# A change to a kernel

A Trainium2 kernel in raw Bass. Each change is traced through the code before it is run; then its result is given, and at the end why.

## The inputs

From the reference program:

~~~python
D_MODEL = 1024
BATCH = 1
SEQ = 512
DEPTH = 1
CHUNK = 64
HEAD_DIM = 64
N_HEADS_SB = 4
N_HEADS_CH = 8
CONV_CH = 256
CONV_WIDTH = 3
N_PREV_CHUNKS = 8
BAND = (N_PREV_CHUNKS + 1) * CHUNK
REL_CLIP = 128
Q_BLOCK = 128
D_SB = N_HEADS_SB * HEAD_DIM
D_CH = N_HEADS_CH * HEAD_DIM
D_MIX = D_SB + D_CH + CONV_CH
D_IN = 3 * D_SB + 3 * D_CH + 3 * CONV_CH
N_OUT_GROUPS = D_MIX // HEAD_DIM
D_FF = ((8 * D_MODEL // 3 + 255) // 256) * 256
EPS = 1e-6
CONV_CH_2 = D_MODEL
CONV_WIDTH_2 = 31
N_Q_HEADS = 16
N_KV_HEADS = 2
GROUP = N_Q_HEADS // N_KV_HEADS
ATTN_W = N_Q_HEADS * HEAD_DIM
KV_W = N_KV_HEADS * HEAD_DIM
WINDOW = 128
BLOCK = 128
ROPE_THETA = 10000.0
PEER_HEADS = 8
N_KEYS = 128
N_EXPERTS = N_KEYS * N_KEYS
PEER_DKEY = 256
PEER_DHALF = PEER_DKEY // 2
PEER_TOPK = 16
PEER_CHUNK = 128
IN_COLS = 2 * CONV_CH_2 + ATTN_W + 2 * KV_W + 2 * D_MODEL
NEG = -1e30
_drawn_inputs = setup_inputs
def setup_inputs(seed=0):
    out = dict(first_inputs(seed))
    for name, value in second_inputs(seed + 1).items():
        if name != "x":
            out[name + "_2"] = value
    return out
def setup_inputs(seed=0):
    import zlib
    import numpy as np
    out = dict(_drawn_inputs(seed))
    spreads = {}
    factors = {'q_norm_w': 4.404,
     'k_norm_w': 5.506,
     'out_norm_w': 3.567,
     'ffn_norm_w': 4.873,
     'norm1_g_2': 8.0,
     'b_in_2': 8.0,
     'conv_b_2': 64.0,
     'conv_ln_g_2': 64.0,
     'conv_ln_b_2': 64.0,
     'attn_sinks_2': 200.0,
     'norm2_g_2': 64.0,
     'final_g_2': 23.037}
    for name, (base, spread) in spreads.items():
        noise = np.random.default_rng([zlib.crc32(name.encode()), seed]).standard_normal(out[name].shape)
        drawn = base * np.exp(spread * noise) if base else spread * noise
        out[name] = __import__('jax').numpy.asarray(drawn.astype(out[name].dtype))
    for name, factor in factors.items():
        out[name] = (out[name] * factor).astype(out[name].dtype)
    return out
~~~

## The kernel

This version passes the check below. Parts that the changes do not touch are left out, as marked.

~~~python
from contextlib import ExitStack
import concourse.bass as bass
import numpy as np
from concourse import mybir
F32 = mybir.dt.float32
F32R = mybir.dt.float32r
F16 = mybir.dt.float16
I32 = mybir.dt.int32
U32 = mybir.dt.uint32
ALU = mybir.AluOpType
ACT = mybir.ActivationFunctionType
AX_X = mybir.AxisListType.X
P = 128
S = 512
D = 1024
KD = D // P
NT = S // P
EPS = 1e-6
HD = 64
SCALE = HD ** -0.5
# ... lines 21 to 27 left out
VAL, GATE, Q2, K2, V2, GCONV, GATTN = 0, 8, 16, 24, 25, 26, 34
Z2_TILES = 42
TAPS = 31
SWA_PAIRS = 8
# ... lines 32 to 61 left out
ORDER2 = [z + c for i in range(4) for z in (VAL + 2 * i, GATE + 2 * i) for c in range(2)]
ORDER2 += [K2, V2] + [Q2 + i for i in range(SWA_PAIRS)] + [GCONV + i for i in range(16)]
assert sorted(ORDER2) == list(range(Z2_TILES))
SWA_STEPS = SWA_PAIRS * NT
BEATS = SWA_STEPS + 3
BEAT_TILE0 = 22
def beat_place(n):
    chunk = n * (Z2_TILES - BEAT_TILE0) * KD // BEATS
    return BEAT_TILE0 + chunk // KD, chunk % KD
# ... lines 71 to 80 left out
GATE_SCALE = 2.0 ** 15
# ... lines 82 to 89 left out
SLOTS = [("in1", Z1_TILES // 2), ("out1", 4), ("ffn", FF_TILES), ("down", FF_TILES // 2),
         ("in2", Z2_TILES // 2), ("ao", 4), ("co", 4), ("out2", 4), ("pq", 8)]
# ... lines 92 to 103 left out
VECS = [("attn_norm", 8), ("ffn_norm", 8), ("norm1", 8), ("norm2", 8), ("final", 8), ("out_norm", 8),
        ("qn", 1), ("kn", 1), ("conv", 6), ("b_in", Z2_TILES), ("conv2", TAPS * 8), ("conv2_b", 8),
        ("ln_g", 8), ("ln_b", 8), ("sinks", 16), ("inv", 1), ("eps", 1), ("one", 1)]
# ... lines 107 to 114 left out
RAW_TILES = 6
IN2_BANKS = [1, 2, 0, 3, 4, 5] + [(t + 1) % 3 for t in range(6, Z2_TILES)]
def rolled(eng, n, unroll, body):
    full = n // unroll
    if full > 1:
        with eng.Fori(0, full) as i:
            for r in range(unroll):
                body(i * unroll + r, r)
    elif full == 1:
        for r in range(unroll):
            body(r, r)
    for r in range(n - full * unroll):
        body(full * unroll + r, r)
def build(nc, ins, out):
    with ExitStack() as ctx:
        def sb(name, shape, dt=F32):
            return ctx.enter_context(nc.sbuf_tensor(name, shape, dt))
        sems = {}
        def sem(name):
            if name not in sems:
                sems[name] = ctx.enter_context(nc.semaphore(name))
            return sems[name]
        cst = sb("cst", [P, len(CST), P])
        vec = sb("vec", [P, NVEC])
        ident, mean, iota, blk64, negtri, negone, upper = (cst[:, i, :] for i in range(len(CST)))
        def v(name, i=0, n=1):
            return vec[:, VAT[name] + i:VAT[name] + i + n]
        ps = ctx.enter_context(nc.psum_tensor("ps", [P, 8, S], F32))
        hh = sb("hh", [P, KD, S], F32R)
        hl = sb("hl", [P, KD, S], F32R)
        xT = sb("xT", [P, KD, S])
        raw = sb("raw", [P, 2, 2048])
        wh = sb("wh", [P, 2, 2048], F32R)
        wl = sb("wl", [P, 2, 2048], F32R)
        early = ExitStack()
        def esb(name, shape, dt=F32, stack=None):
            return (stack or early).enter_context(nc.sbuf_tensor(name, shape, dt))
        tmp = esb("tmp", [P, 2, S])
        sqb = esb("sqb", [P, 2, S])
        lnb = esb("lnb", [P, 2, S])
        one = ExitStack()
        z1 = esb("z1", [P, Z1_TILES, S], stack=one)
        yT = esb("yT", [P, KD, S], stack=one)
        bt = esb("bt", [P, 8, S], stack=one)
        spl = yT[:, SB_PAIRS:SB_PAIRS + NT, :]
        vst = esb("vst", [P, 2, NT, P], stack=one)
        ab = esb("ab", [P, NT, S], stack=one)
        cvst0 = esb("cvst0", [P, NT, P], stack=one)
        cstat = esb("cstat", [P, 3, 8], stack=one)
        cvst = (cvst0, vst[:, 0, :, :])
        csc = (z1[:, 0:2, :], z1[:, 2:4, :], ab[:, 0:2, :])
        cpt = z1[:, 4:6, :]
        hn = tmp
        one.close()
        grouped = ExitStack()
        z1_head = esb("z1_head", [P, QB, S], stack=grouped)
        gh = esb("gh", [P, KD, S], F32R, stack=grouped)
        gl = esb("gl", [P, KD, S], F32R, stack=grouped)
        grouped.close()
        ffn = ExitStack()
        hidh = esb("hidh", [P, FF_TILES, S], F32R, stack=ffn)
        hidl = esb("hidl", [P, FF_TILES, S], F32R, stack=ffn)
        sg, hid = sqb, tmp
        ffn.close()
        two = ExitStack()
        z2 = esb("z2", [P, Z2_TILES, S], stack=two)
        csin = esb("csin", [P, 2, S], stack=two)
        msk = esb("msk", [P, 2 * P], stack=two)
        sstat = esb("sstat", [P, 2, 16], stack=two)
        nsink = esb("nsink", [P, 2 * SWA_PAIRS], stack=two)
        kdup = esb("kdup", [P, 2, S], stack=two)
        spr, spt = (x.rearrange("p r (e n) -> p r e n", e=2) for x in (tmp[:, :, :], sqb[:, :, :]))
        swapped = lnb[:, 0, :]
        two.close()
        views = ExitStack()
        z2r = esb("z2r", [P, K2, S], F32R, stack=views)
        z2_rest = esb("z2_rest", [P, Z2_TILES - K2, S], stack=views)
        csinr = esb("csinr", [P, 2, S], F32R, stack=views)
        views.close()
        def u_tile(z):
            return z2[:, z, :]
        def r_tile(z):
            return z2r[:, z, :]
        def y_high(p):
            return csinr[:, p - 6, :] if p >= 6 else z2r[:, VAL + p, :]
        hold = ExitStack()
        ast = esb("ast", [P, 4, S], stack=hold)
        sel = esb("sel", [P, NT, 3, PH * TOPK], stack=hold)
        tab = ExitStack()
        stage = esb("stage", [P, 2, NKEYS, CHUNK_T], stack=tab)
        slot_g = esb("slot_g", [P, S], stack=tab)
        slot_t = esb("slot_t", [P, 4, S], F16, stack=tab)
        oh1 = esb("oh1", [P, 3, TB, NKEYS], F16, stack=tab)
        tab.close()
        lists = ExitStack()
        at = esb("at", [P, 2, 2, S], stack=lists)
        tt = esb("tt", [P, 2, CHUNKS, 2, CHUNK_T], stack=lists)
        gah = esb("gah", [P, 2, 2, S], F32R, stack=lists)
        gal = esb("gal", [P, 2, 2, S], F32R, stack=lists)
        pf = esb("pf", [P, KD, S], stack=lists)
        fsq, fln = at[:, 0, :, :], at[:, 1, :, :]
        lists.close()
        hold.close()
        rout = ExitStack()
        qT = esb("qT", [P, HC, S], stack=rout)
        pq_in = ExitStack()
        qh = esb("qh", [P, KD, S], F32R, stack=pq_in)
        ql = esb("ql", [P, KD, S], F32R, stack=pq_in)
        pq_in.close()
# ... lines 224 to 253 left out
        angles = tmp
# ... lines 255 to 329 left out
        def _(pool):
# ... lines 331 to 333 left out
                pool.wait_ge(sem("w_hi"), g + 1)
                pool.tensor_tensor(wl[:, b, :], raw[:, b, :], wh[:, b, :].bitcast(F32), ALU.subtract
                                   ).then_inc(sem("w_lo"), 1)
            def lows(a, b):
                rolled(pool, b - a, 2, lambda s, r: low(s + a, (a + r) % 2))
            pool.wait_ge(sem("w_lo"), 2 + 2)
            pool.dma_start(bt[:, :, :], ins["rel_tiles"].rearrange("h p m -> p h m")).then_inc(sem("bt_loaded"), 16)
            pool.wait_ge(sem("bt_loaded"), 16)
            pool.memset(bt[0:64, :, 448:512], NEG).then_inc(sem("bt_ready"), 1)
            pool.wait_ge(sem("w_lo"), FIRST["out1"] + 2 + 2)
            lows(FIRST["out1"] + 2, FIRST["ffn"] + 2)
            with pool.Fori(0, FF_TILES // 2) as i:
                for q in range(2):
                    low(i * 2 + (FIRST["ffn"] + 2 + q), q)
                for q in range(2):
                    pool.wait_ge(sem("hid_h"), i * 2 + (q + 1))
                    pool.tensor_tensor(zt(hidl, i * 2 + q), hid[:, q, :], zt(hidh, i * 2 + q).bitcast(F32),
                                       ALU.subtract).then_inc(sem("hid_l"), 1)
            lows(FIRST["down"] + 2, FIRST["in2"])
            pool.memset(msk[:, :], 0.0).then_inc(sem("msk"), 1)
            pool.wait_ge(sem("msk"), 1)
            pool.affine_select(out=msk[:, :], in_=msk[:, :], pattern=[[1, 2 * P]], compare_op=ALU.is_gt, fill=NEG,
                               base=0, channel_multiplier=-1).then_inc(sem("msk"), 1)
            pool.wait_ge(sem("msk"), 2)
            pool.affine_select(out=msk[:, :], in_=msk[:, :], pattern=[[-1, 2 * P]], compare_op=ALU.is_ge, fill=NEG,
                               base=P, channel_multiplier=1).then_inc(sem("msk"), 1)
            pool.wait_ge(sem("w_lo"), FIRST["in2"] + 2 + 2)
            low(FIRST["in2"] + 2, FIRST["in2"] % 2)
            def swap_halves(tile, count):
                pool.wait_ge(sem("ev_in2"), ORDER2.index(tile) + 1)
                if count == 1:
                    pool.wait_ge(sem("rk"), 1)
                elif count > 1:
                    pool.wait_ge(sem("sw_q"), count - 1)
                for to in range(0, P, HD // 2):
                    of = to + HD // 2 if to % HD == 0 else to - HD // 2
                    pool.dma_start(swapped[to:to + HD // 2, :], u_tile(tile)[of:of + HD // 2, :]).then_inc(sem("swap_in"), 16)
            swap_halves(K2, 0)
            for p in range(SWA_PAIRS):
                swap_halves(Q2 + p, p + 1)
            pool.wait_ge(sem("w_lo"), FIRST["co"] + 2 + 2)
            lows(FIRST["co"] + 2, FIRST["out2"] + 2)
            lows(FIRST["out2"] + 2, FIRST["pq"] + 2)
            lows(FIRST["pq"] + 2, N_SLOTS)
            def low_u(s, b):
                pool.wait_ge(sem("w_hi"), s + (U0 + 1))
                pool.tensor_tensor(wl[:, b, :], raw[:, b, :], wh[:, b, :].bitcast(F32), ALU.subtract
                                   ).then_inc(sem("uv_lo"), 1)
            rolled(pool, TAB0 + 1, 2, low_u)
            pool.wait_ge(sem("y_r"), 1)
            pool.wait_ge(sem("y_g"), POOL_TILES)
            for k in range(POOL_TILES):
                pool.tensor_tensor(pf[:, k, :], pf[:, k, :], fln[:, 1, :], ALU.mult).then_inc(sem("y_p"), 1)
        @block.scalar
        def _(act):
            act.dma_start(vec[:, :], ins["vec"]).then_inc(sem("vec_in"), 16)
            def high(g, b):
                act.wait_ge(sem(f"w_raw{b}"), g * 8 + (16 - 8 * b))
                act.wait_ge(sem("w_used"), g + 1)
                act.activation(wh[:, b, :], raw[:, b, :], ACT.Copy).then_inc(sem("w_hi"), 1)
            def x_high(n, k):
                if n:
                    act.wait_ge(sem("x_tile"), 8 * n + k + 1)
                act.activation(x_split(n)[0][:, k, :], xT[:, k, :], ACT.Copy, scale=v(GAINS[n], k)).then_inc(sem("x_h"), 1)
            def x_square(n, k, x=xT, sq=sqb, ready="x_tile", first=None):
                if n:
                    act.wait_ge(sem(ready), (8 * n if first is None else first) + k + 1)
                act.wait_ge(sem("nm_acc"), 7 * n + (max(1, k - 2) if k >= 2 else 0))
                act.activation(sq[:, k % 2, :], x[:, k, :], ACT.Square).then_inc(sem("nm_sq"), 1)
            def tiles_to_x(name, n):
                for s in range(COUNT[name]):
                    x_high(n, 2 * s)
                    x_square(n, 2 * s)
                    if s < COUNT[name] - 1:
                        high(s + (FIRST[name] + 2), (FIRST[name] + s) % 2)
                    x_high(n, 2 * s + 1)
                    x_square(n, 2 * s + 1)
# ... lines 411 to 414 left out
            def rstd(ms, scratch, dst, done, count):
                act.activation(scratch, ms, ACT.Ln, bias=v("eps")).then_inc(sem(done + "_ln"), 1)
                act.wait_ge(sem(done + "_ln"), count)
                act.activation(dst, scratch, ACT.Exp, scale=-0.5).then_inc(sem(done + "_rs"), 1)
# ... lines 419 to 425 left out
            def first_high(sem_in, part):
                c = slice(512 * part, 512 if part == 0 else 2048)
                act.wait_ge(sem(sem_in), 16)
                act.activation(wh[:, 0, c], raw[:, 0, c], ACT.Copy).then_inc(sem("w_hi" if part else "w0_hi"), 1)
# ... lines 430 to 444 left out
            def values_turned(job, count, dst):
                act.wait_ge(sem("tv_mm"), count)
                act.activation(dst, ps[:, 5, :].rearrange("p (t n) -> p t n", t=NT), ACT.Copy).then_inc(sem("b5"), 1)
            def head_square(z):
# ... lines 449 to 452 left out
                act.activation(sqb[:, m % 2, :], z1[:, z, :], ACT.Square).then_inc(sem("hn_sq"), 1)
            def group_square(j):
# ... lines 455 to 462 left out
                act.activation(sqb[:, m % 2, :], yT[:, j, :], ACT.Square).then_inc(sem("hn_sq"), 1)
            def norm_read(m):
# ... lines 465 to 467 left out
                act.activation(hn[:, m % 2, :], ps[:, 5, :], ACT.Ln, bias=v("eps")).then_inc(sem("b5"), 1)
                act.wait_ge(sem("b5"), BANK5.index(m) + 1)
                act.activation(hn[:, m % 2, :], hn[:, m % 2, :], ACT.Exp, scale=-0.5).then_inc(sem("hn_rs"), 1)
            def sb_logs(n):
                for a in range(NT + 2):
# ... lines 473 to 478 left out
                    if 0 <= a - 1 < NT:
                        b, w, i = NT - a, a * P, 4 * n + a
                        act.wait_ge(sem("sb_abs"), i)
                        act.activation(ab[:, b, 0:w], ab[:, b, 0:w], ACT.Exp, scale=-1.0).then_inc(sem("sb_e"), 1)
                    if a >= 2:
                        b, w, i = NT + 1 - a, (a - 1) * P, 4 * n + a - 1
                        act.wait_ge(sem("sb_e"), i)
                        act.activation(ab[:, b, 0:w], ab[:, b, 0:w], ACT.Ln, bias=v("one")).then_inc(sem("sb_l"), 1)
            def sb_weights(n):
                for a in range(NT):
                    b, w, i = NT - 1 - a, (a + 1) * P, 4 * n + a + 1
                    act.wait_ge(sem("sb_cum"), i)
                    act.activation(ab[:, b, 0:w], ps[:, b, 0:w], ACT.Exp).then_inc(sem("sb_w0"), 1)
            def sb_out(p):
                act.wait_ge(sem("sb_pv"), 2 * p + 2)
                act.activation(yT[:, p, :], ps[:, 4, :], ACT.Copy).then_inc(sem("sb_y"), 1)
# ... lines 495 to 518 left out
            def weights(n):
                r, w = n % 3, (n % NT + 1) * P
                act.wait_ge(sem("ch_m"), n + 1)
                for e in range(2):
                    act.activation(csc[r][:, e, 0:w], csc[r][:, e, 0:w], ACT.Exp, bias=cstat[:, r, e:e + 1],
                                   accum_out=cstat[:, r, 2 + e:3 + e]).then_inc(sem("ch_e"), 1)
            def turned_weights(n):
# ... lines 526 to 529 left out
                act.activation(cpt[:, :, 0:w], ps[:, 2:4, 0:w], ACT.Copy).then_inc(sem("ch_pt"), 1)
            def heads_out(p):
                act.wait_ge(sem("ch_o"), NT * p + NT)
                act.activation(yT[:, SB_PAIRS + p, :], ps[:, 4, :], ACT.Copy).then_inc(sem("ch_y"), 1)
            def group_high(j):
                act.wait_ge(sem("hn_ap"), GROUP_NORMS[j] + 1)
                act.activation(gh[:, j, :], yT[:, j, :], ACT.Copy).then_inc(sem("sp_h"), 1)
# ... lines 537 to 564 left out
                    group_high(SPLIT_BEAT[n])
            assert g == FIRST["out1"] + 2
            heads_out(CH_PAIRS - 1)
            group_square(5)
            group_high(4)
            norm_read(14)
            group_square(7)
            group_high(6)
            group_high(5)
            norm_read(15)
            group_high(7)
            tiles_to_x("out1", 1)
            norm(1, 4)
            g0 = FIRST["ffn"]
            act.preload_act_table(ACT.Silu)
            with act.Fori(0, FF_TILES // 2) as i:
                for q in range(2):
                    act.wait_ge(sem("ffn_g"), i * 2 + (q + 3))
                    act.activation(sg[:, q, :], sg[:, q, :], ACT.Silu).then_inc(sem("ffn_s"), 1)
                for q in range(2):
                    high(i * 2 + (g0 + 2 + q), q)
                for q in range(2):
                    act.wait_ge(sem("ffn_u"), i * 2 + (q + 3))
                    act.activation(zt(hidh, i * 2 + q), hid[:, q, :], ACT.Copy).then_inc(sem("hid_h"), 1)
            act.dma_start(angles_in, ins["positions"]).then_inc(sem("pos_loaded"), 16)
            g0 = FIRST["down"]
            rolled(act, COUNT["down"] - 1, 2, lambda s, r: high(s + (g0 + 2), (g0 + r) % 2))
            for k in range(KD):
                x_high(2, k)
            high(FIRST["in2"] + 1, (FIRST["in2"] + 1) % 2)
            act.wait_ge(sem("rp_a"), 1)
            for k in range(KD):
                x_square(2, k)
            ln_exp_tables()
            def exps(n):
                c, st, p = swa_cols(n), sstat[:, n % 2, :], n // NT
                act.wait_ge(sem("sw_m"), 2 * n + 2)
                for e in range(2):
                    act.activation(spr[:, n % 2, e, c:], spr[:, n % 2, e, c:], ACT.Exp, bias=st[:, 2 + e:3 + e], scale=-1.0,
                                   accum_out=st[:, 6 + e:7 + e]).then_inc(sem("sw_e"), 1)
                for e in range(2):
                    act.activation(st[:, 8 + e:9 + e], st[:, 2 + e:3 + e], ACT.Exp, bias=v("sinks", 2 * p + e)
                                   ).then_inc(sem("sw_e"), 1)
            def scaled(n):
                c, st = swa_cols(n), sstat[:, n % 2, :]
                act.wait_ge(sem("sw_r"), n + 1)
                for e in range(2):
                    act.activation(spr[:, n % 2, e, c:], spr[:, n % 2, e, c:], ACT.Copy, scale=st[:, 12 + e:13 + e]
                                   ).then_inc(sem("sw_p"), 1)
            def turned_weights(n):
                b = swa_cols(n) // P
                act.wait_ge(sem("sw_t"), n + 1)
                if n >= 2:
                    act.wait_ge(sem("sw_o"), n - 1)
                act.activation(spt[:, n % 2, :, :].rearrange("p e (b n) -> p e b n", b=2)[:, :, b:, :],
                               ps[:, 5, :].rearrange("p (e b n) -> p e b n", e=2, b=2)[:, :, b:, :], ACT.Copy
                               ).then_inc(sem("sw_pt"), 1)
            def heads_out(p):
                act.wait_ge(sem("sw_o"), NT * p + NT)
                act.activation(u_tile(Q2 + p), ps[:, 6 + p % 2, :], ACT.Copy).then_inc(sem("sw_y"), 1)
                act.wait_ge(sem("sw_y"), p + 1)
                if p < 6:
                    act.wait_ge(sem("cv2_y"), p + 1)
                else:
                    act.wait_ge(sem("sw_q"), SWA_PAIRS)
                act.activation(y_high(p), u_tile(Q2 + p), ACT.Copy).then_inc(sem("at_h"), 1)
            def beat(n):
                if n >= 7 and (n - 7) % NT == 0:
                    heads_out((n - 7) // NT)
                if 0 <= n - 1 < SWA_STEPS:
                    scaled(n - 1)
                if 0 <= n - 2 < SWA_STEPS:
                    turned_weights(n - 2)
                if n < SWA_STEPS:
                    exps(n)
            def in2_out(t):
                z = ORDER2[t]
                if t < RAW_TILES:
                    act.wait_ge(sem("ev_ps"), t + 1)
                else:
                    tile_done(act, "in2", t // 2, t % 2)
                act.activation(u_tile(z), u_tile(z) if t < RAW_TILES else ps[:, IN2_BANKS[t], :],
                               ACT.Sigmoid if GATE <= z < Q2 else ACT.Identity, bias=v("b_in", z)
                               ).then_inc(sem("ev_in2"), 1)
            def scaled_high(k):
# ... lines 650 to 652 left out
                else:
                    tile_done(act, "in2", (RAW_TILES - 1) // 2, 1)
                act.activation(hh[:, k, :], sqb[:, k % 2, :], ACT.Copy).then_inc(sem("xn_h"), 1)
            g0 = FIRST["in2"]
            for t in range(Z2_TILES + 1):
                for n in beats_in(t):
                    beat(n)
                if t == 3:
                    norm(2, 7)
                    act.activation(csin[:, :, :], angles[:, :, :], ACT.Sin).then_inc(sem("rp_s"), 1)
                    act.preload_act_table(ACT.Sigmoid)
                if t == RAW_TILES - 1:
# ... lines 665 to 671 left out
                if t < Z2_TILES and t % 2:
                    high(g0 + t // 2 + 2, (g0 + t // 2) % 2)
                if t and ORDER2[t - 1] == GATE + 7:
                    ln_exp_tables()
                if t and ORDER2[t - 1] == Q2 + 1:
                    act.wait_ge(sem("sw_vt"), 1)
                    act.activation(u_tile(V2), ps[:, 6, :], ACT.Copy).then_inc(sem("sw_v"), 1)
                    act.wait_ge(sem("rk"), 1)
                    for kv in range(2):
                        for e in range(2):
                            act.activation(kdup[HD * e:HD * e + HD, kv, :], z2[HD * kv:HD * kv + HD, K2, :], ACT.Copy
                                           ).then_inc(sem("kd"), 1)
            heads_out(SWA_PAIRS - 1)
# ... lines 685 to 688 left out
            act.wait_ge(sem("ev_in2"), Z2_TILES)
# ... lines 690 to 695 left out
            for j in range(KD):
# ... lines 697 to 699 left out
                act.activation(sqb[:, j % 2, :], u_tile(GATE + j), ACT.Square).then_inc(sem("ln_sq"), 1)
# ... lines 701 to 706 left out
            for j in range(KD):
# ... lines 708 to 710 left out
                act.activation(tmp[:, j % 2, :], u_tile(GATE + j), ACT.Silu, scale=v("ln_g", j), bias=v("ln_b", j)
                               ).then_inc(sem("sp_t"), 1)
                act.wait_ge(sem("sp_t"), SPLIT["ln"] + j + 1)
                act.activation(hh[:, j, :], tmp[:, j % 2, :], ACT.Copy).then_inc(sem("sp_h"), 1)
# ... lines 715 to 718 left out
            for n in range(KD):
                act.wait_ge(sem("sp_t"), SPLIT["mg"] + n + 1)
                act.activation(r_tile(GATE + n), tmp[:, n % 2, :], ACT.Copy).then_inc(sem("sp_h"), 1)
# ... lines 722 to 726 left out
            for s in range(KD):
# ... lines 728 to 731 left out
                act.activation(hh[:, s, :], tmp[:, s % 2, :], ACT.Copy).then_inc(sem("sp_h"), 1)
            for n in range(NT * 4):
                act.wait_ge(sem("sc_mm"), n + 1)
                act.activation(sc[:, n // 4, 4 * (n % 4):4 * (n % 4) + 4, :],
                               ps[:, n % 2, :].rearrange("p (a n) -> p a n", a=4), ACT.Copy
# ... lines 737 to 749 left out
            act.preload_act_table(ACT.Exp)
            act.activation(sel[:, :, 2, :], sel[:, :, 2, :], ACT.Exp).then_inc(sem("gt_e"), 1)
            act.preload_act_table(ACT.Gelu)
            dots_out(TS, 0)
            for a in range(2):
                act.wait_ge(sem("slot_mm"), a + 1)
                act.activation(slot_t[:, a, :], ps[:, a, :], ACT.Copy).then_inc(sem("slot_t"), 1)
            act.wait_ge(sem("slot_mm"), 3)
            act.activation(slot_g[:, :], ps[:, 2, :], ACT.Copy, scale=GATE_SCALE).then_inc(sem("slot_t"), 1)
            act.wait_ge(sem("slot_t"), 3)
            act.activation(slot_t[:, 2, :], slot_g[:, :], ACT.Copy).then_inc(sem("slot_t"), 1)
            dots_out(TS + 1, 1)
            def dots_and_sums(q, i):
                s = TAB0 + 4 * q + i
                act.wait_ge(sem(f"a_out{i % 2}"), 16 * (s // 2 + 1))
                for j in range(2):
# ... lines 766 to 776 left out
                    for a in range(2):
                        act.wait_ge(sem("tab_mm"), 2 * n + a + 1)
                        c = n % PER_CHUNK * TB + 4 * a
                        act.activation(stage[:, q % 2, :, c:c + 4].rearrange("p e c -> p c e"),
                                       ps[:, 2 * j + a, :].rearrange("p (c e) -> p c e", c=4), ACT.Copy,
                                       scale=1.0 / GATE_SCALE).then_inc(sem("ev_tab"), 1)
# ... lines 783 to 790 left out
            def value_weights(s, b):
                act.wait_ge(sem("ga"), s * 2 + 2)
                act.wait_ge(sem("w_used"), s + (V0 + 1))
                act.activation(gah[:, b, :, :], at[:, b, :, :], ACT.Copy).then_inc(sem("ga_hi"), 1)
# ... lines 795 to 805 left out
            for k in range(POOL_TILES):
                act.activation(pf[:, k, :], xT[:, k, :], ACT.Copy, scale=v("final", k)).then_inc(sem("y_g"), 1)
            act.wait_ge(sem("nm_mm"), 5)
            act.activation(fln[:, 0, :], ps[:, 0, :], ACT.Ln, bias=v("eps")).then_inc(sem("nm_ln"), 1)
            act.wait_ge(sem("nm_ln"), 5)
            act.activation(ps[:, 1, :], fln[:, 0, :], ACT.Exp, scale=-0.5).then_inc(sem("nm_rs"), 1)
            act.activation(fln[:, 1, :], fln[:, 0, :], ACT.Exp, scale=-0.5).then_inc(sem("y_r"), 1)
# ... lines 813 to 816 left out
        def _(pe):
# ... lines 818 to 899 left out
            def norm_mean(m):
                pe.wait_ge(sem("b5"), BANK5.index(m))
                pe.wait_ge(sem("hn_sq"), m + 1)
                nc.tensor.matmul(ps[:, 5, :], blk64, sqb[:, m % 2, :], start=True, stop=True).then_inc(sem("hn_mm"), 1)
# ... lines 904 to 1043 left out
            def scores(n):
# ... lines 1045 to 1049 left out
                for e in range(2):
                    h = slice(HD * e, HD * e + HD)
                    last = nc.tensor.matmul(ps[:, 3 + e, c:2 * P], z2[h, Q2 + p, i * P:i * P + P],
                                            kdup[h, kv, (i - 1) * P + c:(i + 1) * P], start=True, stop=True)
                last.then_inc(sem("sw_sc"), 1)
            def turn(n):
# ... lines 1056 to 1058 left out
                for e in range(2):
                    for k in range(swa_cols(n), 2 * P, P):
                        last = nc.tensor.transpose(ps[:, 5, 2 * P * e + k:2 * P * e + k + P],
                                                   spr[:, n % 2, e, k:k + P], ident)
                last.then_inc(sem("sw_t"), 1)
            def values(n):
# ... lines 1065 to 1069 left out
                for e in range(2):
                    for k in range(c, 2 * P, P):
                        last = nc.tensor.matmul(ps[HD * e:HD * e + HD, 6 + p % 2, i * P:i * P + P],
                                                vn(i - 1 + k // P)[:, HD * kv:HD * kv + HD],
                                                spt[:, n % 2, e, k:k + P], start=(k == c), stop=(k == P))
                last.then_inc(sem("sw_o"), 1)
            def beat(n):
                if n < SWA_STEPS:
                    scores(n)
                if 0 <= n - 2 < SWA_STEPS:
                    turn(n - 2)
                if 0 <= n - 3 < SWA_STEPS:
# ... lines 1082 to 1106 left out
            for t in (RAW_TILES - 2, RAW_TILES):
                pe.wait_ge(sem("w_lo"), g0 + t // 2 + 3)
                if t == RAW_TILES:
                    pe.wait_ge(sem("ev_ps"), 2)
                for k in range(KD):
                    if t == RAW_TILES:
# ... lines 1113 to 1117 left out
                    if t < RAW_TILES and k < KD - 1:
                        last.then_inc(sem("xn_free"), 1)
            for t in range(RAW_TILES + 2, Z2_TILES):
# ... lines 1121 to 1134 left out
                if ORDER2[t] == Q2 + 1:
                    pe.wait_ge(sem("ev_in2"), ORDER2.index(V2) + 1)
# ... lines 1137 to 1140 left out
            for n in range(KD):
# ... lines 1142 to 1144 left out
                if n < 3:
                    pe.wait_ge(sem("ev_in2"), Z2_TILES - 2 + n)
                elif n < 5:
                    pe.wait_ge(sem("sw_m"), 2 * SWA_STEPS)
                elif n == 5:
                    pe.wait_ge(sem("sw_pt"), SWA_STEPS)
                else:
                    pe.wait_ge(sem("ev_ao"), n - 5)
                for k in range(KD):
                    if n == 0:
                        pe.wait_ge(sem("at_l"), k + 1)
                    last = three(ps[:, AO_BANKS[n], :], piece(wh, b, k, half), piece(wl, b, k, half),
                                 y_high(k), r_tile(Q2 + k), k == 0, k == KD - 1)
# ... lines 1158 to 1290 left out
        def _(dve):
# ... lines 1292 to 1309 left out
            def x_sum(n, k, sq=sqb, total=sq_sum):
                dve.wait_ge(sem("nm_sq"), 8 * n + k + 1)
                if k == 1:
                    dve.tensor_tensor(total, sq[:, 0, :], sq[:, 1, :], ALU.add).then_inc(sem("nm_acc"), 1)
                elif k > 1:
                    dve.wait_ge(sem("nm_acc"), 7 * n + k - 1)
                    dve.tensor_tensor(total, total, sq[:, k % 2, :], ALU.add).then_inc(sem("nm_acc"), 1)
            def add_to_x(name, n):
                for k in range(KD):
                    tile_done(dve, name, k // 2, k % 2)
                    dve.tensor_tensor(xT[:, k, :], xT[:, k, :], ps[:, bank_of(name, k), :], ALU.add
# ... lines 1321 to 1323 left out
            def weight_low(g):
                dve.wait_ge(sem("w_hi"), g + 1)
                dve.tensor_tensor(wl[:, g % 2, :], raw[:, g % 2, :], wh[:, g % 2, :].bitcast(F32), ALU.subtract
                                  ).then_inc(sem("w_lo"), 1)
# ... lines 1328 to 1339 left out
            weight_low(1)
            for k in range(KD):
                x_sum(0, k)
            weight_low(2)
            dve.wait_ge(sem("nm_rs"), 1)
            def z1_tile(t):
                tile_done(dve, "in1", t // 2, t % 2)
                z, bank = ORDER1[t], IN1_BANKS[t]
                if z in range(QA, QA + SB_PAIRS):
                    dve.scalar_tensor_tensor(z1[:, z, :], ps[:, bank, :], SCALE, rs, ALU.mult, ALU.mult
# ... lines 1350 to 1354 left out
            weight_low(3)
            for t in (4, 5):
                z1_tile(t)
            def softplus(n):
                for a in range(NT + 1):
                    if a < NT:
                        b, w, i = NT - 1 - a, (a + 1) * P, NT * n + a + 1
                        dve.wait_ge(sem("sb_l"), i)
                        dve.scalar_tensor_tensor(spl[:, b, 0:w], ps[:, b, 0:w], 0.0, ab[:, b, 0:w], ALU.max, ALU.add
# ... lines 1364 to 1387 left out
            weight_low(4)
# ... lines 1389 to 1392 left out
            weight_low(5)
# ... lines 1394 to 1399 left out
            weight_low(6)
# ... lines 1401 to 1405 left out
            weight_low(7)
            dve.wait_ge(sem("bt_ready"), 1)
            def shifted(n):
# ... lines 1409 to 1413 left out
                dve.scalar_tensor_tensor(csc[r][:, :, 0:w], ps[:, 0:2, 0:w], SCALE, bt[:, 2 * p:2 * p + 2, (3 - i) * P:S],
                                         ALU.mult, ALU.add).then_inc(sem("ch_s"), 1)
                dve.wait_ge(sem("ch_s"), n + 1)
                dve.tensor_reduce(cstat[:, r, 0:2], csc[r][:, :, 0:w], AX_X, ALU.max, negate=True).then_inc(sem("ch_m"), 1)
            def divided(n):
                r, w = n % 3, (n % NT + 1) * P
                dve.wait_ge(sem("ch_e"), 2 * n + 2)
                dve.reciprocal(cstat[:, r, 4:6], cstat[:, r, 2:4]).then_inc(sem("ch_r"), 1)
# ... lines 1422 to 1425 left out
            def conv_part(c, a, b):
                y, hc = yT[:, SB_PAIRS + CH_PAIRS + c, :], z1[:, GC + c, :]
                for op in range(a, b):
# ... lines 1429 to 1434 left out
                    elif op < 4:
                        back = op - 1
                        dve.wait_ge(sem("cv_1"), 4 * c + op)
                        dve.scalar_tensor_tensor(y[:, back:S], hc[:, 0:S - back], v("conv", 3 * c + 2 - back), y[:, back:S],
                                                 ALU.mult, ALU.add).then_inc(sem("cv_1"), 1)
# ... lines 1440 to 1449 left out
            for n in range(CH_BEATS):
# ... lines 1451 to 1463 left out
                if n >= 2 and any(t % 2 for t in tiles_done_in(n - 2)):
                    weight_low(g)
# ... lines 1466 to 1474 left out
            weight_low(g)
# ... lines 1476 to 1511 left out
            whole, angle = sqb[:, 0, :], sqb[:, 1, :]
# ... lines 1513 to 1515 left out
            for q, shift in ((0, np.pi / 2), (1, 0.0)):
                a = angles[:, q, :]
                chain(dve.tensor_scalar(whole, angle, 1.0 / two_pi, shift / two_pi, ALU.mult, ALU.add))
                chain(dve.tensor_scalar(whole, whole, to_whole, None, ALU.add))
                chain(dve.tensor_scalar(whole, whole, -to_whole, None, ALU.add))
                chain(dve.scalar_tensor_tensor(a, whole, -part1, angle, ALU.mult, ALU.add))
                chain(dve.scalar_tensor_tensor(a, whole, -part2, a, ALU.mult, ALU.add))
                chain(dve.scalar_tensor_tensor(a, whole, -part3, a, ALU.mult, ALU.add))
                chain(dve.tensor_scalar(a, a, float(shift), limit, ALU.add, ALU.min))
                chain(dve.tensor_scalar(a, a, -limit, None, ALU.max))
            dve.sem_inc(sem("rp_a"), 1)
            for k in range(KD):
# ... lines 1528 to 1531 left out
                dve.tensor_tensor(xT[:, k, :], xT[:, k, :], ps[:, k, :], ALU.add).then_inc(sem("x_tile"), 1)
                if k == 0:
                    dve.wait_ge(sem("w_lo"), FIRST["in2"] + 2)
                    weight_low(FIRST["in2"])
# ... lines 1536 to 1538 left out
            weight_low(FIRST["in2"] + 1)
            for k in range(KD):
                x_sum(2, k)
            dve.tensor_scalar(nsink[:, :], v("sinks", 0, 2 * SWA_PAIRS), -1.0, None, ALU.mult).then_inc(sem("ns"), 1)
            conv_steps = TAPS + 1
            conv_done = 0
            def conv_step(n):
# ... lines 1546 to 1548 left out
                if m == 0:
                    if q == 0:
                        dve.wait_ge(sem("ev_in2"), ORDER2.index(GATE + 2 * i + 1) + 1)
# ... lines 1552 to 1556 left out
                if back == 0:
                    dve.tensor_scalar(acc, u, w, v("conv2_b", j), ALU.mult, ALU.add).then_inc(sem(f"cv2_{q}"), 1)
                else:
                    dve.scalar_tensor_tensor(acc[:, back:S], u[:, 0:S - back], w, acc[:, back:S], ALU.mult, ALU.add
                                             ).then_inc(sem("cv2_y" if m == TAPS else f"cv2_{q}"), 1)
            def ln_sums(i):
                for j in (2 * i, 2 * i + 1):
                    dve.wait_ge(sem("cv2_y"), j + 1)
                    if j == 1:
                        dve.tensor_tensor(ln_sum, u_tile(GATE), u_tile(GATE + 1), ALU.add).then_inc(sem("ln_s"), 1)
                    elif j > 1:
                        dve.wait_ge(sem("ln_s"), j - 1)
                        dve.tensor_tensor(ln_sum, ln_sum, u_tile(GATE + j), ALU.add).then_inc(sem("ln_s"), 1)
            def taps(count):
                nonlocal conv_done
                for n in range(conv_done, min(conv_done + count, KD * conv_steps)):
                    conv_step(n)
                conv_done = min(conv_done + count, KD * conv_steps)
            def scaled_out(t):
                if t == 0:
                    dve.wait_ge(sem("nm_rs"), 3)
                tile_done(dve, "in2", t // 2, t % 2)
                dve.tensor_tensor(u_tile(ORDER2[t]), ps[:, IN2_BANKS[t], :], rs, ALU.mult).then_inc(sem("ev_ps"), 1)
            def scaled_x():
                for k in range(KD + 1):
                    if k < KD:
                        if k >= 2:
                            dve.wait_ge(sem("xn_l"), k - 1)
                        dve.scalar_tensor_tensor(sqb[:, k % 2, :], xT[:, k, :], v("norm1", k), rs, ALU.mult, ALU.mult
                                                 ).then_inc(sem("xn"), 1)
                    if k:
                        dve.wait_ge(sem("xn_h"), k)
                        dve.tensor_tensor(hl[:, k - 1, :], sqb[:, (k - 1) % 2, :], hh[:, k - 1, :].bitcast(F32), ALU.subtract
                                          ).then_inc(sem("xn_l"), 1)
            def roped(tile, count, done):
                x = u_tile(tile)
                dve.wait_ge(sem("rp_s"), 1)
                dve.wait_ge(sem("swap_in"), 64 * count + 64)
                dve.tensor_tensor(swapped, swapped, csin[:, 1, :], ALU.mult).then_inc(sem("rp_1"), 1)
                dve.tensor_tensor(x, x, csin[:, 0, :], ALU.mult).then_inc(sem("rp_2"), 1)
                taps(1)
                dve.wait_ge(sem("rp_1"), count + 1)
                dve.wait_ge(sem("rp_2"), count + 1)
                dve.tensor_tensor(x, x, swapped, ALU.add).then_inc(sem(done), 1)
            def masked(n):
                c, st, p = swa_cols(n), sstat[:, n % 2, :], n // NT
                if n == 0:
                    dve.wait_ge(sem("msk"), 3)
                dve.wait_ge(sem("sw_sc"), n + 1)
                if n >= 2:
                    dve.wait_ge(sem("sw_t"), n - 1)
                for e in range(2):
                    dve.tensor_tensor_reduce(spr[:, n % 2, e, c:], ps[:, 3 + e, c:2 * P], msk[:, c:], -SCALE,
                                             nsink[:, 2 * p + e:2 * p + e + 1], ALU.add, ALU.min,
                                             accum_out=st[:, 2 + e:3 + e]).then_inc(sem("sw_m"), 1)
                taps(1)
            def shares(n):
                st = sstat[:, n % 2, :]
                dve.wait_ge(sem("sw_e"), 4 * n + 4)
                dve.tensor_tensor(st[:, 10:12], st[:, 6:8], st[:, 8:10], ALU.add).then_inc(sem("sw_a"), 1)
                taps(1)
                dve.wait_ge(sem("sw_a"), n + 1)
                dve.reciprocal(st[:, 12:14], st[:, 10:12]).then_inc(sem("sw_r"), 1)
            def y_low(p):
# ... lines 1621 to 1627 stand in the diff
                    masked(n)
                if n % NT == 1 and n // NT + 1 < SWA_PAIRS:
# ... lines 1630 to 1636 stand in the diff
                scaled_out(t)
            dve.wait_ge(sem("w_lo"), g0 + 3 + 2)
            for t in range(4, Z2_TILES + 1):
                for n in beats_in(t):
# ... lines 1641 to 1656 stand in the diff
            g0 = FIRST["ao"]
            def attended(n):
                tile_done(dve, "ao", n // 2, n % 2)
                if n == 0:
# ... lines 1661 to 1667 stand in the diff
            ln_sums(2)
            ln_sums(3)
            attended(0)
            weight_low(g0 + 2)
            attended(1)
            def ln_square_sum(j):
                dve.wait_ge(sem("ln_sq"), j + 1)
                if j == 1:
                    dve.tensor_tensor(ln_sum, sqb[:, 0, :], sqb[:, 1, :], ALU.add).then_inc(sem("ln_acc"), 1)
                elif j > 1:
                    dve.wait_ge(sem("ln_acc"), j - 1)
                    dve.tensor_tensor(ln_sum, ln_sum, sqb[:, j % 2, :], ALU.add).then_inc(sem("ln_acc"), 1)
            dve.wait_ge(sem("ln_m"), 1)
            for j in range(KD):
                dve.tensor_tensor(u_tile(GATE + j), u_tile(GATE + j), ps[:, 6, :], ALU.subtract
                                  ).then_inc(sem("ln_x"), 1)
                if j >= 2:
                    ln_square_sum(j - 2)
            attended(2)
            ln_square_sum(KD - 2)
            ln_square_sum(KD - 1)
            weight_low(g0 + 3)
            attended(3)
            dve.wait_ge(sem("ln_rs"), 1)
            def ln_scaled(j):
                dve.wait_ge(sem("ln_sq"), j + 1)
                dve.tensor_tensor(u_tile(GATE + j), u_tile(GATE + j), lnb[:, 1, :], ALU.mult
                                  ).then_inc(sem("ln_n"), 1)
            ln_scaled(0)
            ln_scaled(1)
            weight_low(g0 + 4)
            for j in range(KD):
                if j + 2 < KD:
                    ln_scaled(j + 2)
                dve.wait_ge(sem("sp_h"), SPLIT["ln"] + j + 1)
                dve.tensor_tensor(hl[:, j, :], tmp[:, j % 2, :], hh[:, j, :].bitcast(F32), ALU.subtract
# ... lines 1704 to 1706 left out
                if j == 5:
                    weight_low(g0 + 5)
            dve.wait_ge(sem("gates"), 2 * KD)
            for n in range(KD):
# ... lines 1711 to 1714 left out
                dve.tensor_tensor(tmp[:, n % 2, :], u_tile(GATTN + n), u_tile(GCONV + n), ALU.add
                                  ).then_inc(sem("sp_t"), 1)
                dve.wait_ge(sem("sp_h"), SPLIT["mg"] + n + 1)
                dve.tensor_tensor(r_tile(VAL + n), tmp[:, n % 2, :], r_tile(GATE + n).bitcast(F32), ALU.subtract
# ... lines 1719 to 1721 left out
            for s in range(COUNT["pq"]):
# ... lines 1723 to 1728 left out
                dve.scalar_tensor_tensor(tmp[:, s % 2, :], xT[:, s, :], v("norm2", s), rs, ALU.mult, ALU.mult
                                         ).then_inc(sem("sp_t"), 1)
                dve.wait_ge(sem("sp_h"), SPLIT["n3"] + s + 1)
                dve.tensor_tensor(hl[:, s, :], tmp[:, s % 2, :], hh[:, s, :].bitcast(F32), ALU.subtract
# ... lines 1733 to 1738 left out
            def unit(t, half, count):
# ... lines 1740 to 1766 left out
                step(dve.tensor_tensor(cand4, pairs[:, :, 0, :].unsqueeze(3).to_broadcast(grid),
                                       pairs[:, :, 1, :].unsqueeze(2).to_broadcast(grid), ALU.add))
# ... lines 1769 to 1779 left out
                for c in range(2):
# ... lines 1781 to 1787 left out
                    step(dve.tensor_reduce(chosen[:, c, :], cand_t[:, :].rearrange("p (s j) -> p s j", j=TOPK), AX_X, ALU.add))
# ... lines 1789 to 1803 left out
            chain(dve.tensor_reduce(sums, gates, AX_X, ALU.add))
            chain(dve.reciprocal(rec, sums))
# ... lines 1806 to 1853 left out
            for c in range(KD):
# ... lines 1855 to 1858 left out
                dve.tensor_tensor(xT[:, c, :], xT[:, c, :], ps[:, c, :], ALU.add).then_inc(sem("y_sum"), 1)
# ... lines 1860 to 1878 left out
def kernel(**inputs):
# ... lines 1880 to 1886 left out
    packed = {
# ... lines 1888 to 1894 left out
        "sinks": np.tile(a["attn_sinks_2"], (P, 1)),
# ... lines 1896 to 1906 left out
    slots = [by_cols(first), by_cols(a["w_out"][0]), gate_up, down,
             by_cols(a["w_in_2"][0])[[z // 2 for z in ORDER2[::2]]],
# ... lines 1909 to 1929 left out
~~~

## The check

Each version is built for the chip and then run in the instruction-level simulator with its race detector on. The run must end, and the outputs must be finite and agree with the reference within bounds. A version can fail by a data race, a semaphore race, a deadlock, NaN or inf, wrong values, a read of memory that it has not written, or a refusal by the build. The simulator fills memory that was never written with NaN and refuses most reads of bytes that still belong to an earlier tile.

## Change 1, to the kernel above

~~~diff
--- before.py
+++ after.py
@@ -1621,7 +1621,8 @@
                 dve.wait_ge(sem("at_h"), p + 1)
                 dve.tensor_tensor(r_tile(Q2 + p), u_tile(Q2 + p), y_high(p).bitcast(F32), ALU.subtract).then_inc(sem("at_l"), 1)
             def beat(n):
-                taps(1)
+                if n % NT != 1:
+                    taps(1)
                 if 0 <= n - 1 < SWA_STEPS:
                     shares(n - 1)
                 if n < SWA_STEPS:
@@ -1630,7 +1631,8 @@
                     roped(Q2 + n // NT + 1, n // NT + 2, "sw_q")
                 if n >= 9 and (n - 9) % NT == 0:
                     y_low((n - 9) // NT)
-                taps(1)
+                if n % NT != 1:
+                    taps(1)
             g0 = FIRST["in2"]
             dve.wait_ge(sem("ns"), 1)
             for t in range(3):
@@ -1641,16 +1643,18 @@
                     beat(n)
                 if t <= RAW_TILES:
                     scaled_out(t - 1)
-                if RAW_TILES <= t < BEAT_TILE0:
-                    taps(7 if t % 2 else 5)
-                if t % 2 == 0 and t < Z2_TILES:
+                if t % 2 == 0 and t <= RAW_TILES:
                     weight_low(g0 + t // 2 + 1)
                 if t == 4:
                     scaled_x()
-                if ORDER2[t - 1] == Q2 + 1:
+                if ORDER2[t - 1] == Q2:
                     roped(K2, 0, "rk")
                 if ORDER2[t - 1] == Q2 + 2:
                     roped(Q2, 1, "sw_q")
+                if RAW_TILES <= t < BEAT_TILE0:
+                    taps(7 if t % 2 else 5)
+                if t % 2 == 0 and RAW_TILES < t < Z2_TILES:
+                    weight_low(g0 + t // 2 + 1)
                 if t == 30:
                     ln_sums(0)
                     ln_sums(1)
@@ -1661,7 +1665,7 @@
                     dve.wait_ge(sem("gates"), KD)
                 dve.tensor_tensor(u_tile(GATTN + n), u_tile(GATTN + n), ps[:, AO_BANKS[n], :], ALU.mult
                                   ).then_inc(sem("ev_ao"), 1)
-            taps(2)
+            taps(14)
             y_low(SWA_PAIRS - 1)
             weight_low(g0 + 1)
             taps(KD * conv_steps)
~~~

### Trace

1. The diff, hunk by hunk, all on the VectorE queue.
   - `beat(n)`: the opening `taps(1)` is skipped when `n % NT == 1`.
   - `beat(n)`: the closing `taps(1)` is skipped for the same n.
   - Tile loop: `weight_low` runs before `scaled_x` for t = 4, 6, and after the roped calls and taps for t = 8 and later. `roped(K2, 0, "rk")` moves from the tile after Q2+1 to the tile after Q2. The block `taps(7 if t % 2 else 5)` moves below the roped calls. Touched: wl halves, w_lo, rk, swap_in, swapped, z2 tiles, cv2 semaphores.
   - Tail: `taps(2)` becomes `taps(14)` before `y_low(7)`.

2. Positions in ORDER2. The first 16 entries are VAL/GATE pairs, with GATE+2i+1 at index 4i+3. K2 is at 16, V2 at 17, and Q2..Q2+7 at 18..25. So `ORDER2[t - 1] == Q2` gives t = 19 (Q2+1 gave t = 20), and Q2+2 gives t = 21.

3. Can `roped(K2)` at t = 19 wait for something that needs a later VectorE instruction? It waits on rp_s (ScalarE, t = 3) and swap_in >= 64. The Pool issues those four swaps after ev_in2 >= 17, which needs tile 16, slot 8 of in2. Its low part is `weight_low(g0 + 8)`, issued at t = 14, and g0+10 is out by t = 18. The 64 is the full count of four DMAs, so all four have landed. Nothing circular here.

4. Who shares `swapped` with the earlier K2 roping? The Pool's next writes are `swap_halves(Q2, 1)`, which waits for rk >= 1. The later ones wait on sw_q count - 1. Each waits for the final add's own increment, so the reuse is guarded wherever the roping stands. At t = 21, `roped(Q2, 1, "sw_q")` waits for swap_in >= 128, which needs ev_in2 >= 19 and rk >= 1. Both are reachable: tile 18 is slot 9.

5. `weight_low` order. Calls are still g0+3 at t = 4, g0+4 at t = 6, g0+5 at t = 8 and so on, one each and ascending. At t = 4 it precedes `scaled_x()` and waits for w_hi of slot g0+3. ScalarE makes that `high` at `t % 2`, t = 3, inside its loop. For t = 3 the printed order is norm(2, 7), the Sin, then possibly left-out lines for t = 5, then `high(g0 + 1 + 2)`. The scaled_high calls that need `xn` belong to the `t == RAW_TILES - 1` block, which is t = 5, after that high. Its w_used wait is served by the raw tiles 0 to 3, whose results are scaled_out(0..3), issued earlier. At t = 6 slot g0+4 comes from ScalarE's t = 5, after scaled_high, which the VectorE served at t = 4. No cycle shows.

6. Does moving taps below roped starve or unorder a tap? Taps in the t range need ev_in2 >= 4i + 4, at most 16, met long before. Within `roped`, `taps(1)` still sits between the products and the add. The taps touch VAL/GATE tiles, while roping touches K2/Q2 tiles, csin and swapped. These are disjoint.

7. Now the number of taps, since `taps` is the only producer of cv2_y. Who waits for cv2_y? ScalarE `heads_out(p)`: `if p < 6: act.wait_ge(sem("cv2_y"), p + 1)`. It is the first thing in ScalarE's `beat(n)` for n = 7 + 4p, before `exps(n)` of the same beat. On the VectorE, `shares(n - 1)` waits `sem("sw_e"), 4 * n + 4` with its own argument. So VectorE beat 8+4p cannot pass shares(7+4p) until exps(7+4p), which lies behind heads_out(p). The taps issued before that wait must therefore finish channel p. The `taps(1)` inside `shares` comes after the wait, so it does not help.

8. When is a channel finished? `conv_steps = 32`, and cv2_y is incremented at `m == TAPS`, m = 31. The index split stands in left-out lines. The printed ones show one wait for both gates of a pair at m = 0, q = 0, and separate chains cv2_0 and cv2_1, which fits two channels interleaved within 64 steps. Under that reading channel 2i finishes at count 64i + 63 and channel 2i+1 at 64i + 64. For channels 0..5 this gives 63, 64, 127, 128, 191, 192. If the channels ran one after another, channel 4 would finish at 160. The two alternating semaphores speak for interleaving.

9. Taps before beat 0. For t = 6..21 there are eight fives and eight sevens, 96 in all. The two ropings add 2, giving 98, unchanged by the diff.

10. Taps per beat after the change. An ordinary beat has 1 opening, 1 in shares, 1 in masked and 1 closing, so 4. Beat 0 has no shares, so 3. Up to beat 25, a beat with n % 4 == 1 has shares, masked and roped only, so 3 (it was 5). Beats 0..3 give 3+3+4+4 = 14, and each later group of four up to beat 27 gives 4+3+4+4 = 15. The first tap of beat 8+4p adds 1. The count at the blocking wait is 98 + 14 + 15 + 15p + 1 = 128 + 15p.

11. Values at that wait:
    - p = 0: 128, needed 63.
    - p = 1: 143, needed 64.
    - p = 2: 158, needed 127.
    - p = 3: 173, needed 128.
    - p = 4: 188, needed 191.
    - p = 5: 203, needed 192.

    Before the change the groups were 16 then 17, so the count was 98 + 16 + 17 + 17p + 1 = 132 + 17p, which at p = 4 is 200, nine to spare. The change takes two taps from each of six beats (1, 5, 9, 13, 17, 21), twelve in all, and 200 - 12 = 188.

12. Following p = 4 to its end. ScalarE in beat 23 stands at cv2_y >= 5 inside heads_out(4), while steps 0..187 have been issued and channel 4 ends in step 190. VectorE in beat 24 did its one opening tap and stands at sw_e >= 96 in shares(23). Those increments come from exps(23), behind ScalarE's wait. No other engine issues conv steps, and `ln_sums`, `weight_low` and `y_low` contain none. The `taps(14)` that makes up the number stands after the whole tile loop. Both queues are in order, so neither can step around.

13. The tail otherwise: taps(14) then `y_low(7)` only delays at_l, and `taps(KD * conv_steps)` finishes whatever remains. `ln_sums(0)`, `ln_sums(1)` at t = 30 need cv2_y >= 4, count 128, which the same queue has already issued.

14. Weighing. The roping move, the slot order and the swapped buffer hold by their own waits. The thinned taps leave channel 4 three steps short when ScalarE asks for it, and this does not depend on timing. The only uncertainty is the unseen step split. The forecast is a deadlock between ScalarE in heads_out(4) and VectorE in shares(23).

Verdict before the run: it deadlocks (chance of passing: 8 in 100).

### Result

The version deadlocked.

~~~text
DeadlockException: Deadlock detected!
simulate(): machine quiescent with 11 timeline(s) still parked — deadlock:
  Core 0: DVE waits for ACT, ACT waits for DVE.
  The program has branches, so an instruction said to be still to come may never run.
  Core 0: DVE is stuck at I-9455 (TensorTensor, kernel.py:1616): sw_e (Sem185) is 92 and must be >= 96. ACT I-1565 (Activation, kernel.py:603) would add 1, but comes 5 instructions after I-1557, where ACT is stuck; 35 more instructions would add to it.
  Core 0: ACT is stuck at I-1557 (Activation, kernel.py:630): cv2_y (Sem192) is 4 and must be >= 5. DVE I-9467 (TensorScalarPtr, kernel.py:1560) would add 1, but comes 9 instructions after I-9455, where DVE is stuck; 3 more instructions would add to it.
  Core 0: PE is stuck at I-5823 (EventSemaphore, just before kernel.py:1061): sw_p (Sem187) is 44 and must be >= 46. ACT I-1559 (Activation, kernel.py:612) would add 1, but comes 1 instruction after I-1557, where ACT is stuck; 19 more instructions would add to it.
  Core 0: SP is stuck a
~~~

## Trying a fix

Steps 7 to 12 of the trace found this fault. ScalarE's `cv2_y` is 4 and needs 5 in `heads_out(4)`; VectorE's `sw_e` is 92 and needs 96 in `shares(23)`. With 188 conv steps issued and likely 191 needed, a repair that adds taps must issue three more before beat 24 stalls.

~~~diff
--- before.py
+++ after.py
@@ -1653,5 +1653,5 @@
                     roped(Q2, 1, "sw_q")
                 if RAW_TILES <= t < BEAT_TILE0:
-                    taps(7 if t % 2 else 5)
+                    taps(7 if t % 2 else 6)
                 if t % 2 == 0 and RAW_TILES < t < Z2_TILES:
                     weight_low(g0 + t // 2 + 1)
~~~

Eight even tiles each issue one more step, so the count at the wait is 136 + 15p: 196 for channel 4 against 191, and 211 for channel 5 against 192. The thinned beats stay. Earlier taps still need only gates likely long finished, and `taps` caps the total at 256. The remaining risk is a fault in the tail, which the failed run never reached, or the unseen step split. Chance of passing: 90 in 100.

The patched version passed the check.

The run confirms that eight more steps before beat 0 free both queues, and that the tail, unseen before, passes; the patched version was not run on a chip. The patch cures the fault and keeps the thinned beats. Of the twelve steps that the thinning took away before the wait for channel 4, it puts eight back, ahead of beat 0. The figure 191 rests on the left-out step split. Restoring one of the two guarded taps would also do by count, 194 (not run).

## Why change 1 failed

The deciding rule comes from the code: two in-order queues that wait for each other need every counted increment issued before the wait that closes the loop. Before the change, two more taps in each of six beats put the count at 200. The Trainium skill's PSUM page calls the ScalarE and VectorE queues strict FIFO, so a chip would hang too (not run).

The trace in hindsight. The forecast before the first run was right, and steps 10 to 12 decided it. Step 8 rested on left-out lines for the interleaving of two channels. The deadlock supports it: with channels one after another, channel 4 would be complete at 160, and the count could not stand at 4 with 188 taps issued. PE's stall is a knock-on, since `scaled(22)` stands behind ScalarE's wait. The patched version leaves the moved roping and the slot order of steps 3 to 6 as the change made them, and it passed.

To carry over. When filler work on one queue is thinned or moved and another queue waits for its count, add up the filler issued before each wait that closes the loop back, at every trip, because the shortfall can first appear at a middle one.
